# A change to a kernel

A Trainium2 kernel in Tile. Each change is traced through the code before it is run; then its result is given, and at the end why.

## The inputs

From the reference program:

~~~python
D_MODEL = 1024
BATCH = 1
SEQ = 1024
DEPTH = 1
D_MIX = D_MODEL
D_POOL = D_MIX // 2
POOL_WINDOWS = (2, 4, 8, 16)
N_POOL_GROUPS = len(POOL_WINDOWS)
POOL_GROUP = D_POOL // N_POOL_GROUPS
HEAD_DIM = 64
D_ATTN = D_MIX - D_POOL
N_HEADS = D_ATTN // HEAD_DIM
N_KV_HEADS = 2
GQA_GROUP = N_HEADS // N_KV_HEADS
D_KV = N_KV_HEADS * HEAD_DIM
WINDOW = 128
BLOCK = 128
IN_WIDTHS = (D_POOL, D_POOL, D_ATTN, D_KV, D_KV, D_ATTN)
D_IN = sum(IN_WIDTHS)
EPS = 1e-6
NEG_INF = -1e30
CHUNK = 64
Q_BLOCK = 128
H_FOX = 8
H_CHK = 8
W_FOX = H_FOX * HEAD_DIM
W_CHK = H_CHK * HEAD_DIM
LEFT_CHUNKS = 8
MAX_REL = 128
N_REL = 2 * MAX_REL + 1
N_BRANCH = 2
D_FF = 4 * D_MODEL
NEG = -1e30
N_IN = 3 * W_FOX + H_FOX + 3 * W_CHK + N_BRANCH * D_MODEL
SPLITS = tuple(np.cumsum([W_FOX, W_FOX, W_FOX, H_FOX, W_CHK, W_CHK, W_CHK]).tolist())
_drawn_inputs = setup_inputs
def setup_inputs(seed=0):
    out = dict(first_inputs(seed))
    for name, value in second_inputs(seed + 1).items():
        if name != "x":
            out[name + "_2"] = value
    return out
def setup_inputs(seed=0):
    import zlib
    import numpy as np
    out = dict(_drawn_inputs(seed))
    spreads = {}
    factors = {'attn_sinks': 5.432,
     'norm1_2': 8.0,
     'rel_bias_2': 3.264,
     'norm2_2': 3.597,
     'final_norm_2': 2.673}
    for name, (base, spread) in spreads.items():
        noise = np.random.default_rng([zlib.crc32(name.encode()), seed]).standard_normal(out[name].shape)
        drawn = base * np.exp(spread * noise) if base else spread * noise
        out[name] = __import__('jax').numpy.asarray(drawn.astype(out[name].dtype))
    for name, factor in factors.items():
        out[name] = (out[name] * factor).astype(out[name].dtype)
    return out
~~~

## The kernel

This version passes the check below. Parts that the changes do not touch are left out, as marked.

~~~python
import heapq
import math
from collections import deque
from contextlib import ExitStack
import concourse.bass as bass
import concourse.tile as tile
from concourse import mybir
from concourse.masks import make_identity
from concourse._compat import with_exitstack
F32 = mybir.dt.float32
F32R = mybir.dt.float32r
I32 = mybir.dt.int32
# ... lines 13 to 16 left out
D = 1024
# ... lines 18 to 22 left out
class Emit:
    def __init__(self, ctx, tc, a):
        self.tc, self.nc, self.a = tc, tc.nc, a
        pool = lambda n, b, **kw: ctx.enter_context(tc.tile_pool(name=n, bufs=b, **kw))
        self.cp = pool("const", 1)
        self.up = pool("half", NU)
        self.sp = pool("row", 6)
        self.st = pool("stat", 12)
        self.mmp = pool("mm", 2, space=PSUM)
        self.ssp = pool("ss", 1, space=PSUM)
        self.tp = pool("tp", 2, space=PSUM)
        self.op = pool("oo", 2, space=PSUM)
        self.t = 0.0
        self.seq = 0
        self.heap = []
        self.pending = {}
        self.streams = []
        self.dense, self.wide, self.turn = False, False, 0
    def at(self, dt, fn, tag=None):
        self.seq += 1
        heapq.heappush(self.heap, (self.t + dt, self.seq, fn, tag))
        if tag is not None:
            self.pending[tag] = (self.t + dt, self.seq)
    def _pop(self):
        _, q, fn, tag = heapq.heappop(self.heap)
# ... lines 48 to 50 left out
    def need(self, tag):
        while tag in self.pending:
            self._pop()
    def flush(self):
        while self.heap:
            self._pop()
# ... lines 57 to 62 left out
    def u(self, dt=F32, name="u"):
        return self.up.tile([128, 512], dt, name=name, tag="u")
    def row(self, name="r"):
        return self.sp.tile([128, 1040], F32, name=name, tag="r")
    def stat(self, n=4, name="st"):
        return self.st.tile([128, 8], F32, name=name, tag="st")
    def mmt(self):
        self.turn += 1
        if self.wide:
            pool, tag = ((self.mmp, "mm"), (self.op, "O"), (self.tp, "T"))[self.turn % 3]
            return pool.tile([128, 512], F32, name="mm" + tag, tag=tag)
        if self.dense and self.turn % 2:
            return self.op.tile([128, 512], F32, name="mmo", tag="O")
        return self.mmp.tile([128, 512], F32, name="mm", tag="mm")
    def mm(self, out, lhsT, rhs, start, stop, skip=False):
        self.nc.tensor.matmul(out=out, lhsT=lhsT, rhs=rhs, start=start, stop=stop, skip_group_check=skip)
        n = rhs.shape[-1]
        self.pe(max(106.0, n / 2.4 + 3))
# ... lines 81 to 83 left out
    def hi(self, out, in_):
        self.nc.scalar.copy(out, in_)
    def lo(self, out, in0, hi, eng=None):
        (eng or self.nc.vector).tensor_tensor(out=out, in0=in0, in1=hi.bitcast(F32), op=ALU.subtract)
    def rstd(self, ss, n=1):
# ... lines 89 to 93 left out
class Weights:
    def __init__(self, e):
        self.e, self.specs, self.raw, self.parts = e, [], {}, {}
        self.index, self.n_dma, self.n_split = {}, 0, 0
        self.ahead_split, self.ahead_dma = 1, 3
        self.boost = {}
        self.goal, self.next, self.gap = -1, 0.0, 2300.0
        e.streams.append(self)
    def add(self, name, halves):
        self.index[name] = len(self.specs)
        self.specs.append((name, halves))
# ... lines 105 to 107 left out
        tiles = []
        for src, k in self.specs[i][1]:
# ... lines 110 to 112 left out
        self.raw[i] = tiles
# ... lines 114 to 126 left out
    def want(self, i_split, i_dma, goal=-1):
        n = len(self.specs)
        while self.n_dma <= min(max(i_dma, i_split, goal), n - 1):
            self._dma()
        self.goal = max(self.goal, min(goal, n - 1))
        while self.n_split <= min(i_split, n - 1):
            self._split()
    def get(self, name, ahead=None, half=0):
        i = self.index[name]
        a = self.boost.get(half and (name, half) or name, self.ahead_split) if ahead is None else ahead
        self.want(i, i + max(a, self.ahead_dma), i + a)
        return self.parts[name]
    def pop(self, name):
        return self.parts.pop(name)
class Stream:
    def __init__(self, e, gap):
        self.e, self.steps, self.pos, self.goal, self.next, self.gap = e, [], 0, 0, 0.0, gap
        self.mark = {}
        e.streams.append(self)
    def add(self, fn, key=None):
        self.steps.append(fn)
        if key is not None:
            self.mark[key] = len(self.steps)
    def _one(self):
        fn, self.steps[self.pos] = self.steps[self.pos], None
        self.pos += 1
        fn()
    def tick(self):
        if self.pos < min(self.goal, len(self.steps)) and self.e.t >= self.next:
            self._one()
            self.next = self.e.t + self.gap
    def need(self, key, ahead):
        i = self.mark[key]
        while self.pos < i:
            self._one()
        self.goal = max(self.goal, i + ahead)
class Filler:
    def __init__(self, items):
        self.items = deque(items)
        self.left = sum(i[1] for i in items)
        self.done = set()
        self.cur = None
    def step(self):
        while True:
            if self.cur is None:
                if not self.items:
                    return None
                key, _, fn, *ready = self.items[0]
                if ready and not ready[0]():
                    return None
                self.items.popleft()
                self.cur = (key, fn())
            try:
                d = next(self.cur[1])
                self.left -= d
                return d
            except StopIteration:
                self.done.add(self.cur[0])
                self.cur = None
# ... lines 186 to 199 left out
def run(gen):
    for _ in gen:
        pass
class Group:
    def __init__(self, e, kind, h, G, needs=()):
        self.e, self.kind, self.h, self.G, self.needs = e, kind, h, G, needs
        self.qs = list(range(4 * G, 4 * G + 4))
# ... lines 207 to 212 left out
        if kind == "swa":
            banks = [(0, 2), (1, 3)] if G == 0 else [(4, 6), (3, 5, 7)]
        elif G == 0:
            banks = [(0,), (1, 3), (2,)]
        elif kind == "fox":
            banks = [(0,), (1,), (2,), (3,), (4,), (5, 7), (6,)]
        else:
            banks = [(3,), (4,), (2, 0), (5, 7), (1, 6)]
        self.banks = []
        for bank in banks:
# ... lines 223 to 228 left out
        self.tiles = [self.qs[0:2], self.qs[2:4]] if pair else [[i] for i in self.qs]
        self.pair = pair
        self.sb = {}
        self.ready = {}
        self.nb, self.na = len(self.banks), len(self.tiles)
@with_exitstack
def block_kernel(ctx: ExitStack, tc: tile.TileContext, a: dict):
    e = Emit(ctx, tc, a)
    nc = e.nc
    W = Weights(e)
    ctx.enter_context(tc.manual_schedule())
    V, ACT, POOL, SY = nc.vector, nc.scalar, nc.gpsimd, nc.sync
# ... lines 241 to 247 left out
    def rowhalf(w, kt, ch):
        return (w[kt * 128:(kt + 1) * 128, ch * 512:(ch + 1) * 512].unsqueeze(1), 1)
    W.add("k", colunit(w_in, 1536))
    W.add("v", colunit(w_in, 1664))
    W.add("q0", colunit(w_in, 1024))
    for c, n in FILL1:
        if c not in "oh":
            nm, c0 = {"a": ("ag", 1792), "q": ("q", 1024), "u": ("u", 0), "g": ("pg", 512)}[c]
            W.add(nm + n, colunit(w_in, c0 + 128 * int(n)))
    for ch in range(2):
        for j in range(4):
            W.add(f"wo{ch}{j}", [rowhalf(a["w_out"][0], kt, ch) for kt in (2 * j, 2 * j + 1)])
    W.add("va0", colunit(w_in2, 1024, 256))
    W.add("ka0", colunit(w_in2, 512))
    W.add("qa0", colunit(w_in2, 0))
    fill2 = []
    for p in range(8):
# ... lines 265 to 269 left out
        if p == 1:
            fill2.append(("va1", 1024 + 256, "v"))
        if p == 3:
            fill2.insert(len(fill2) - 2, ("vc0", 1544 + 1024, "v"))
        if p == 5:
            fill2.append(("vc1", 1544 + 1024 + 256, "v"))
        for j in range(2):
            fill2.append((f"g{2 * p + j}", 3080 + 128 * (2 * p + j), "g"))
    for name, c, kind in fill2:
        W.add(name, colunit(w_in2, c, 256 if kind == "v" else 128))
# ... lines 280 to 288 stand in the diff
        eng.dma_start(out=r[:, 0:D], in_=x_d[t * 128:(t + 1) * 128, :])
        return r
    gains = cp.tile([128, 3, 8], F32, name="gains")
    def load_gain(i, n):
        SY.dma_start(out=gains[:, i], in_=a[n][0].rearrange("(k p) -> p k", p=128))
    xr = {t: load_x(t, SY) for t in range(2)}
    W.want(-1, 0)
    load_gain(0, "norm_pre")
    xr.update({t: load_x(t, SY) for t in range(2, 4)})
    W.want(-1, 1)
    xr.update({t: load_x(t, SY) for t in range(4, 6)})
    W.want(-1, 2)
# ... lines 301 to 311 left out
    POOL.memset(e.mhalf, -0.5)
    def load_consts():
        load_gain(1, "norm1_2")
        load_gain(2, "norm2_2")
        SY.dma_start(out=sinks, in_=a["attn_sinks"].to_broadcast([128, 8]))
        SY.dma_start(out=dist, in_=a["c_dist"])
        SY.dma_start(out=ratio, in_=a["c_ratio"])
        SY.dma_start(out=pscale, in_=a["pool_scale"][0].rearrange("(k p) -> p k", p=128))
        SY.dma_start(out=fb[:, 0:8], in_=a["forget_bias_2"].to_broadcast([128, 8]))
# ... lines 321 to 324 left out
        POOL.affine_select(out=tri, in_=ones, pattern=[[1, 128]], compare_op=ALU.is_ge, fill=0.0, base=0, channel_multiplier=-1)
        V.tensor_scalar(out=pscale, in0=pscale, scalar1=0.5, scalar2=None, op0=ALU.mult)
        V.tensor_scalar(out=nsinks, in0=sinks, scalar1=-1.0, scalar2=None, op0=ALU.mult)
    def sumsq(src, acc):
        j = e.ssp.tile([128, 1024], F32, name="junk", tag="S")
        n = src.shape[-1]
        ACT.activation(j[:, 0:n], src, AF.Square, accum_out=acc)
# ... lines 332 to 334 left out
            ps = e.tp.tile([128, 512], F32, name="tp", tag="T")
# ... lines 336 to 341 left out
            def f(ps=ps, h=h, l=l, g=g):
                V.scalar_tensor_tensor(out=l, in0=ps, scalar=g, in1=h.bitcast(F32), op0=ALU.mult, op1=ALU.subtract)
# ... lines 344 to 346 left out
        for half in range(2):
            for k in range(KT):
                del hT[key, half, k]
    def g_T(name, half, key, evac, pop=False, ahead=None):
        parts = W.get(name, ahead, half)
        ps = e.mmt()
        for k in range(KT):
            wh, wl = parts[k // 4]
# ... lines 355 to 366 left out
        yield from g_T(name, 1, key, evac, pop=True)
# ... lines 368 to 375 left out
    def split(src, key=None, dt=0.0, store=None, eng=None):
        h, l = e.u(F32R, "sh"), e.u(F32R, "sl")
        e.at(dt, lambda: e.hi(h, src))
        e.at(dt + 600, lambda: e.lo(l, src, h, eng), key)
        return h, l
# ... lines 381 to 391 left out
                def f(q=q, r=r, hi_r=hi_r, lo_r=lo_r, sc=scales[j]):
                    V.scalar_tensor_tensor(out=q[lo_r], in0=ps[r], scalar=sc, in1=q[hi_r].bitcast(F32),
                                           op0=ALU.mult, op1=ALU.subtract)
# ... lines 395 to 419 left out
            def f(kh=kh, kl=kl, r=r, j=j):
                ACT.copy(kh[64:128], ps[r])
                V.tensor_tensor(out=kl[0:64], in0=ps[r], in1=kh[0:64].bitcast(F32), op=ALU.subtract)
# ... lines 423 to 428 left out
    def v_finish1(half):
        ps = e.tp.tile([128, 512], F32, name="tp", tag="T")
# ... lines 431 to 433 left out
        for j in range(2):
            v = e.u(F32R, "v")
            vv = v.rearrange("p (a d) -> p a d", d=128)
            src = ps[:, j * 256:(j + 1) * 256].rearrange("p (a d) -> p a d", d=64)
            ACT.copy(vv[:, :, 0:64], src)
            def f(vv=vv, src=src):
                V.tensor_tensor(out=vv[:, :, 64:128], in0=src, in1=vv[:, :, 0:64].bitcast(F32), op=ALU.subtract)
# ... lines 441 to 445 left out
    def g_V(kind, g, t, last):
        name = f"v{kind[0] if kind == 'chk' else 'a'}{g}"
        parts = W.get(name)
        half, c = t // 4, slice((t % 4) * 128, (t % 4) * 128 + 128)
        ps = e.mmt()
        for k in range(KT):
            wh, wl = parts[k // 2]
# ... lines 453 to 463 left out
        src = ps[:, 0:256].rearrange("p (a d) -> p a d", d=64)
        ACT.copy(vv[:, :, 0:64], src)
        def f():
            V.tensor_tensor(out=vv[:, :, 64:128], in0=src, in1=vv[:, :, 0:64].bitcast(F32), op=ALU.subtract)
# ... lines 468 to 473 left out
    cb, cT = {}, [None]
# ... lines 475 to 483 left out
        POOL.affine_select(out=d[:, w - 128:w], in_=d[:, w - 128:w], pattern=[[-1, 128]], compare_op=ALU.is_ge,
                           fill=NEG, base=0, channel_multiplier=1)
# ... lines 486 to 488 left out
    def att_A(g, n):
        ps = e.ssp.tile([128, 1024], F32, name="S", tag="S")
        todo = [att_S(g, i, ps, 512 * (i % 2) if g.pair else 0) for i in g.tiles[n]]
        t = 100
        for w, f1, f2, f3, i in todo:
# ... lines 494 to 496 left out
            t3 = t + w * 0.83 + 400
# ... lines 498 to 500 left out
    def att_S(g, i, ps, off):
# ... lines 502 to 514 left out
        for half in range(2):
            lo, hi = max(k0, 512 * half), min(k1, 512 * half + 512)
# ... lines 517 to 523 left out
        src = ps[:, k0 + off:k1 + off]
# ... lines 525 to 552 left out
        def f3():
# ... lines 554 to 568 left out
        for kb, qs, o in entries:
# ... lines 570 to 580 left out
        ps = e.tp.tile([128, 512], F32, name="tp", tag="T")
        entries, w = g.banks[n]
        for kb, qs, o in entries:
# ... lines 584 to 597 left out
    def o_done(g):
# ... lines 599 to 602 left out
        dst = OT[kind, p, G]
        tmp = e.u(name="otmp")
        O = g.O
# ... lines 606 to 615 left out
    def steps(groups):
        prev = None
        for g in list(groups) + [None]:
# ... lines 619 to 622 left out
            while ia < na or ib < nb:
                if ib >= nb or (ia < na and ia * nb <= ib * na * 1.25):
                    order.append(("A", ia))
                    ia += 1
                else:
                    order.append(("B", ib))
                    ib += 1
            for w, n in order:
                if w == "A":
                    yield (g.needs if n == 0 else ()), est["S"]
                    att_A(g, n)
                else:
                    t = max([prev.ready[i] for _, qs, _ in prev.banks[n][0] for i in qs] + [est["T"][0]])
                    if n == 2:
                        t = max(t, est["O"][0])
                    yield (), t
                    att_B(prev, n)
            prev = g
        while pts:
            yield (), e.t + 1500
            att_PV()
    def weave(groups, filler, keep):
        n = sum(g.na + g.nb for g in groups) + 2
        for needs, t in steps(groups):
            t0 = e.t
            filler.ensure(needs)
# ... lines 649 to 654 stand in the diff
            sumsq(xt, ss[:, j:j + 1])
        else:
            jn = e.up.tile([128, 1024], mybir.dt.bfloat16, name="junk", tag="u")
            V.scalar_tensor_tensor(out=jn, in0=xt, scalar=1.0, in1=xt, op0=ALU.mult, op1=ALU.mult,
                                   accum_out=ss[:, j:j + 1])
    def prep_scale(r, j, t, eng):
        xt = xr[t][:, 0:D]
        if eng is ACT:
            ACT.activation(xt, xt, AF.Copy, scale=r[:, j:j + 1])
        else:
            V.tensor_scalar(out=xt, in0=xt, scalar1=r[:, j:j + 1], scalar2=None, op0=ALU.mult)
    def transpose_quarter(half, qd, xs, gi, key):
        c = slice(256 * qd, 256 * qd + 256)
        bank = {}
        def some(kk, js):
            if kk not in bank:
                bank[kk] = (e.tp if kk % 2 else e.op).tile([128, 512], F32, name="tq", tag="T" if kk % 2 else "O")
            for k2 in range(2):
                for j in js:
                    k = 2 * kk + k2
                    e.tr(bank[kk][:, 256 * k2 + 128 * j:256 * k2 + 128 * j + 128],
# ... lines 676 to 678 left out
        yield 872.0
        for kk in range(4):
            some(kk, (1,))
            ps = bank[kk]
            for k2 in range(2):
# ... lines 684 to 688 left out
                src = ps[:, 256 * k2:256 * k2 + 256]
                ACT.activation(h[:, c], src, AF.Copy, scale=g)
                def f(h=h, l=l, g=g, src=src):
                    V.scalar_tensor_tensor(out=l[:, c], in0=src, scalar=g, in1=h[:, c].bitcast(F32),
                                           op0=ALU.mult, op1=ALU.subtract)
                e.at(300, f, (key, half, k) if qd else (key, half, k, 0))
            yield 436.0
    def g_Tq(name, half, qd, key, ps):
        parts = W.get(name)
        c2 = slice(256 * qd, 256 * qd + 256)
        for k in range(KT):
            wh, wl = parts[k // 4]
# ... lines 701 to 707 left out
    def interleave(main, side, start, every):
        side, n = side(), 0
        for _ in main:
            t = start()
            if side is not None and t is not None and e.t >= t:
                n += 1
                if n % every == 0:
                    try:
                        next(side)
                    except StopIteration:
                        side = None
        if side is not None:
            run(side)
# ... lines 721 to 738 left out
    for _ in range(2):
        next(kq)
    prep_scale(r2, 0, 2, V)
    for _ in range(3):
# ... lines 743 to 751 left out
    for _ in range(4):
# ... lines 753 to 760 left out
    for _ in range(2):
# ... lines 762 to 775 left out
        SY.dma_start(out=r.rearrange("p (g f) -> p g f", g=4), in_=a["pool_w"][0].rearrange("g p f -> p g f"))
# ... lines 777 to 791 left out
    def pool_sums(g):
        src = ut.pop(g)
# ... lines 794 to 800 left out
        V.tensor_tensor(out=cur[:, 16:32], in0=cur[:, 16:32], in1=ratio[:, 16 * g:16 * g + 16], op=ALU.mult)
        V.scalar_tensor_tensor(out=cur[:, 16:1040], in0=cur[:, 16:1040], scalar=1.0 / w, in1=src[:, 16:1040],
                               op0=ALU.mult, op1=ALU.subtract)
        for half in range(2):
# ... lines 805 to 808 left out
        for half in halves:
# ... lines 810 to 812 left out
            ps = e.tp.tile([128, 512], F32, name="tp", tag="T")
# ... lines 814 to 820 left out
            def f(ps=ps, sg=sg, y=y):
                V.scalar_tensor_tensor(out=y, in0=ps, scalar=pscale[:, g:g + 1], in1=sg, op0=ALU.mult, op1=ALU.mult)
# ... lines 823 to 845 left out
    items = [fill1[c](int(n)) for c, n in FILL1]
# ... lines 847 to 852 left out
    def n_group(ps, lhs, half, t, wparts, kts, ch=None):
        c = slice((t % 4) * 128, (t % 4) * 128 + 128)
        n = len(kts)
        for i, k in enumerate(kts):
            h, l = lhs[k, half]
            wh, wl = wparts[k]
            e.mm(ps, h[:, c], wh, i == 0, False)
            e.mm(ps, h[:, c], wl, False, False)
            e.mm(ps, l[:, c], wh, False, i == n - 1)
            yield 650.0
    gpost = [e.u(name="gp") for _ in range(2)]
    for j in range(2):
        SY.dma_start(out=gpost[j], in_=a["norm_post"][:, 512 * j:512 * j + 512].to_broadcast([128, 512]))
    y0, ssy = {}, {}
    wo_order = [4, 5, 6, 0, 1, 2, 7, 3]
    def out1(ch, ts):
        if ch not in wo:
            wo.clear()
            wp = wo[ch] = {}
            for j in range(4):
                parts = W.get(f"wo{ch}{j}", 3 - j)
                wp[2 * j], wp[2 * j + 1] = parts
                W.pop(f"wo{ch}{j}")
        wp = wo[ch]
        base = W.index[f"wo{ch}3"]
# ... lines 878 to 896 left out
    def out1_evac(ch, t, ps):
# ... lines 898 to 901 left out
        ss = ssy[t]
# ... lines 903 to 907 left out
        xt = x1t.pop(t)
# ... lines 909 to 918 left out
        def f3():
# ... lines 920 to 932 left out
    fl = Filler(items)
# ... lines 934 to 951 left out
    def load_f():
        r = e.u(name="wr")
        SY.dma_start(out=r[:, 0:64].rearrange("p (k f) -> p k f", k=8),
                     in_=w_in2[:, 1536:1544].rearrange("(k p) f -> p k f", p=128))
        ws = [e.u(F32R, "wf") for _ in range(2)]
# ... lines 957 to 969 left out
        ps = e.mmt()
# ... lines 971 to 981 left out
    def decay():
        fps = e.tp.tile([128, 512], F32, name="tp", tag="T")
# ... lines 984 to 1003 left out
        def f3():
# ... lines 1005 to 1009 left out
            cps = e.tp.tile([128, 512], F32, name="tp", tag="T")
# ... lines 1011 to 1028 left out
        cb[h] = [e.u(name="cb") for _ in range(2)]
# ... lines 1030 to 1045 left out
    for _ in range(6):
# ... lines 1047 to 1051 left out
        SY.dma_start(out=r[0:8, 127:383], in_=a["rel_rev"][:, 0:256])
        V.tensor_copy(r[0:8, 0:127], r[0:8, 127:128].to_broadcast([8, 127]))
        SY.dma_start(out=a["e_d"], in_=r[0:8, 0:383])
# ... lines 1055 to 1058 left out
        SY.dma_start(out=b[:, 384:640],
                     in_=a["k_d"][h, 127:127 + 382 * 128].rearrange("(q c) -> q c", c=382)[:, 0:256])
# ... lines 1061 to 1088 left out
    items = []
# ... lines 1090 to 1107 left out
    fl = Filler(items)
# ... lines 1109 to 1122 left out
    weave(groups, fl, 21000.0)
    oT = {}
    orow = {}
    def oa_load(p, G):
        orow[p, G] = e.u(name="oa")
        SY.dma_start(out=orow[p, G], in_=a["o_d"][p, G])
    def o_split():
        for half in range(2):
            for p in range(4):
                e.at(4000 + 2000 * (4 * half + p), lambda half=half, p=p: oT.__setitem__(
                    (p, half), split(orow.pop((p, half)), ("o", p, half))), ("os", p, half))
                oa_load(p, half)
    o_split()
    W.ahead_split = 1
    while fl.step() is not None:
        pass
    e.flush()
    drop_h("h1")
    for half in range(2):
        for p in range(4):
            oT[4 + p, half] = ob.pop((p, half))
    e.dense = True
    gt, mT = {}, {}
    def g_load(j):
        for half in range(2):
# ... lines 1148 to 1159 stand in the diff
                    ps = e.mmt()
                    wh, wl = parts[b]
                    for k in range(4):
                        c = slice(k * 128, k * 128 + 128)
                        e.need(("o", 4 * b + k, half))
                        h, l = oT[4 * b + k, half]
                        e.mm(ps, wh[:, c], h, k == 0, False)
                        e.mm(ps, wh[:, c], l, False, False)
                        e.mm(ps, wl[:, c], h, False, k == 3)
                        yield 650.0
                    g = gt.pop((b, j, half))
                    e.at(50, lambda ps=ps, g=g: V.scalar_tensor_tensor(out=g, in0=g, scalar=1.0, in1=ps,
                                                                       op0=ALU.add, op1=ALU.mult))
# ... lines 1173 to 1219 stand in the diff
                r = e.rstd(ss[:, 2:3])
                xs = e.row("xs")
                for j in range(2):
                    V.tensor_scalar(out=xs[:, 512 * j:512 * j + 512], in0=x2[t, j], scalar1=r, scalar2=None, op0=ALU.mult)
                xs2[t] = xs
                def f4():
# ... lines 1226 to 1285 stand in the diff
            for n, c in (("b1", 2 * q), ("b2", 2 * q + 1)):
                for s in range(2):
                    r = e.u(name="wr")
                    SY.dma_start(out=r.rearrange("p (k f) -> p k f", k=4),
                                 in_=w_up[s * 512:(s + 1) * 512, c * 128:(c + 1) * 128].rearrange("(k p) f -> p k f", p=128))
                    F.raw[q, n, s] = r
        F.source(ld, *((q, n, i) for n in ("b1", "b2") for i in range(2)))
    B11, B21, B12, B22 = ("b1", 0), ("b1", 1), ("b2", 0), ("b2", 1)
    def up_steps(qs):
        sp = lambda q, b, i, last: F.split((q, *b), (q, i), last)
        cm = lambda q, d, x, y: F.comb((q, *d), (q, *x), (q, *y), SUB)
        T3 = ("t3", 0)
        for q in qs:
            sp(q, B11, 1, False)
        for q in qs:
            sp(q, B21, 2, False)
            cm(q, T3, B12, B22), cm(q, B12, B12, B11), cm(q, B11, B22, B12), cm(q, B21, B21, B11)
        for b, i in ((B21, 4), (B12, 5), (B11, 6), (T3, 7), (B22, 3)):
            for q in qs:
                sp(q, b, i, True)
    def up_steps1(q):
        sp = lambda q, b, i, last: F.split((q, *b), (q, i), last)
        cm = lambda d, x, y: F.comb((q, *d), (q, *x), (q, *y), SUB)
        T3 = ("t3", 0)
        if q < 16:
            sp(q, B11, 1, False)
        if q > N0:
            sp(q - 1, B22, 3, True), sp(q - 1, B21, 4, True)
        if q < 16:
            sp(q, B21, 2, False)
            cm(T3, B12, B22), cm(B12, B12, B11), cm(B11, B22, B12)
            sp(q, B11, 6, False), sp(q, B12, 5, True)
            cm(B21, B21, B11)
            F.step(lambda: F.raw.pop((q, *B11)))
            sp(q, T3, 7, True)
    up_steps(range(N0))
    for q in range(N0, 17):
        up_steps1(q)
    n_up = len(F.s.steps)
    ANAME = {1: "11", 2: "12", 3: "s4", 4: "22", 5: "s1", 6: "s2", 7: "s3"}
    def a_load(q, i):
        r = e.u(name="ha")
        SY.dma_start(out=r, in_=hid_d[q, i])
        F.raw[q, "a", i] = r
    def w_load(q, n, j, ch):
# ... lines 1331 to 1363 stand in the diff
        HA[key, k] = (h, l)
        e.at(dt, lambda: e.hi(h, r))
        e.at(dt + 650, lambda: e.lo(l, r, h, eng), ("A", key, k))
    def tr4(half, k, ps=None):
        if ps is None:
            ps = e.tp.tile([128, 512], F32, name="tp", tag="T")
        for j in range(4):
            e.tr(ps[:, j * 128:(j + 1) * 128], xs2[4 * half + j][:, k * 128:(k + 1) * 128], ident)
        return ps
    def prep0():
        for t in range(4):
            e.need(("xs2", t))
        for k in range(KT):
            ps = tr4(0, k)
            key = ("11", k) if k < 4 else ("12", k - 4)
            r = HR[key] = e.u(name="hr")
            h, l = HA[key] = e.u(F32R, "hh"), e.u(F32R, "hl")
            g = gains[:, 2, k:k + 1]
            e.at(50, lambda ps=ps, h=h, g=g: ACT.activation(h, ps, AF.Copy, scale=g))
            e.at(650, lambda ps=ps, r=r, g=g: ACT.activation(r, ps, AF.Copy, scale=g))
            e.at(800, lambda ps=ps, h=h, l=l, g=g: V.scalar_tensor_tensor(
                out=l, in0=ps, scalar=g, in1=h.bitcast(F32), op0=ALU.mult, op1=SUB), ("A", *key))
            yield 436.0
        for t in range(4):
            xs2.pop(t)
    def prep1():
        for t in range(4, 8):
            e.need(("xs2", t))
        for k in range(4):
            if k > 1:
                e.need(("s2", k - 2))
            two = e.ssp.tile([128, 1024], F32, name="S", tag="S") if k % 2 else None
            p21, p22 = (tr4(1, k + 4 * j, None if two is None else two[:, 512 * j:512 * j + 512]) for j in range(2))
            g1, g2 = gains[:, 2, k:k + 1], gains[:, 2, k + 4:k + 5]
            r11, r12 = HR.pop(("11", k)), HR.pop(("12", k))
            x21, s1, s3, s2 = (e.u(name="hr") for _ in range(4))
            h, l = HA["22", k] = e.u(F32R, "hh"), e.u(F32R, "hl")
            stt = lambda out, ps, g, y, op: V.scalar_tensor_tensor(out=out, in0=ps, scalar=g, in1=y, op0=ALU.mult, op1=op)
            e.at(50, lambda p22=p22, h=h, g2=g2: ACT.activation(h, p22, AF.Copy, scale=g2))
            e.at(50, lambda p21=p21, x21=x21, g1=g1: ACT.activation(x21, p21, AF.Copy, scale=g1))
            e.at(800, lambda p21=p21, s3=s3, g1=g1, r11=r11: stt(s3, p21, g1, r11, SUB))
            e.at(1500, lambda p22=p22, s1=s1, g2=g2, x21=x21: stt(s1, p22, g2, x21, ADD))
            e.at(2200, lambda p22=p22, l=l, g2=g2, h=h: stt(l, p22, g2, h.bitcast(F32), SUB), ("A", "22", k))
            e.at(2900, lambda p22=p22, s2=s2, g2=g2, s3=s3: stt(s2, p22, g2, s3, ADD), ("s2", k))
            asplit("s1", k, s1, 2400, POOL)
            asplit("s3", k, s3, 4500, POOL)
            asplit("s2", k, s2, 5500, V)
            e.at(12000 + 1000 * k, lambda r12=r12, s2=s2: V.tensor_tensor(out=r12, in0=r12, in1=s2, op=SUB))
            asplit("s4", k, r12, 14000 + 1000 * k, POOL)
            yield 872.0
        for t in range(4, 8):
            xs2.pop(t)
    def prod(ps, q, i, first=True, ahead=11):
        wh, wl = F.take((q, i), ahead)
        for k in range(4):
            e.need(("A", ANAME[i], k))
# ... lines 1420 to 1429 left out
    def relu2(c, src, q, n, dt=650):
        def f():
            ACT.activation(c, src, AF.Relu)
            ACT.activation(c, c, AF.Square)
            hs[q, n] = c
            if len([1 for x in hs if x[0] == q]) == 4:
                due[0] = max(e.t + 4000, due[0] + 9000)
                e.at(due[0] - e.t, lambda: sums(q))
        e.at(dt, f)
    def sums(q):
        h11, h12, h21, h22 = (hs.pop((q, n)) for n in ("11", "12", "21", "22"))
        s1, s3 = e.u(name="hc"), e.u(name="hc")
        V.tensor_tensor(out=s3, in0=h21, in1=h11, op=SUB)
        V.tensor_tensor(out=s1, in0=h21, in1=h22, op=ADD)
        store(q, 1, h11), store(q, 4, h22), store(q, 5, s1), store(q, 7, s3)
        s2 = h21
        def f():
            V.tensor_tensor(out=s2, in0=h22, in1=s3, op=ADD)
            s4 = e.u(name="hc")
            V.tensor_tensor(out=s4, in0=h12, in1=s2, op=SUB)
            store(q, 2, h12), store(q, 6, s2), store(q, 3, s4)
# ... lines 1451 to 1453 left out
    def vadd(out, ps, sb):
        V.tensor_tensor(out=out, in0=ps, in1=sb, op=ADD)
    def up_first():
        qs = range(N0)
# ... lines 1458 to 1483 left out
            def f(q=q, ps=ps):
                u3 = e.u(name="u3")
                vadd(u3, ps, st[1, q])
                c = st.pop((4, q))
                V.tensor_tensor(out=c, in0=c, in1=u3, op=ADD)
                relu2(c, c, q, "21", 1900)
                V.tensor_tensor(out=u3, in0=st[5, q], in1=u3, op=ADD)
                relu2(u3, u3, q, "22", 3000)
                V.tensor_tensor(out=st[1, q], in0=st[1, q], in1=st.pop((5, q)), op=ADD)
# ... lines 1493 to 1496 left out
            def f(q=q, ps=ps):
                c = st.pop((1, q))
                vadd(c, ps, c)
                relu2(c, c, q, "12")
            e.at(50, f)
    def up_pairs(q0):
# ... lines 1503 to 1506 left out
        def total(q, ps, n, name):
            c = st.pop((n, q))
            vadd(c, ps, c)
            relu2(c, c, q, name, 750)
        for q in range(q0, 17):
            if q == 14:
                F.look = 20
            ahead = 11 if q < 14 else 20
            if q < 16:
                X[q] = e.mmt()
                yield from prod(X[q], q, 1, True, ahead)
                e.at(50, lambda q=q: keep(1, q, X[q]), ("p1", q))
            if q > q0:
                p = q - 1
                e.need(("c22", p))
                yield from prod(Vb[p], p, 3, False, ahead)
                e.at(50, lambda p=p: total(p, Vb.pop(p), 2, "12"))
                e.need(("u3", p))
                yield from prod(X[p], p, 4, False, ahead)
                e.at(50, lambda p=p: relu2(e.u(name="hc"), X.pop(p), p, "21", 0))
            if q < 16:
                Y = e.mmt()
                yield from prod(Y, q, 2, True, ahead)
                e.need(("p1", q))
                e.at(50, lambda q=q, Y=Y: total(q, Y, 1, "11"))
                yield from prod(X[q], q, 6, False, ahead)
                e.at(50, lambda q=q: keep(2, q, X[q]), ("u2", q))
                Vb[q] = e.mmt()
                yield from prod(Vb[q], q, 5, True, ahead)
                e.need(("u2", q))
# ... lines 1537 to 1545 stand in the diff
    run(up_pairs(N0))
    HA.clear()
    acc = {}
    gfin = e.row("gf")
    SY.dma_start(out=gfin[:, 0:D], in_=a["final_norm_2"].unsqueeze(0).to_broadcast([128, D]))
    def x_load(n, t):
# ... lines 1552 to 1583 stand in the diff
            ssf[t] = e.stat(name="ss3")
        xgf[t, ch] = x
        sumsq(x, ssf[t][:, n:n + 1])
    def finish(i, t):
        if i == 2:
            e.at(800, lambda: square(t, 0, acc.pop(("11", t)), 0))
            e.at(2500, lambda: gain(t, 0))
        elif i == 4:
            e.at(800, lambda: square(t + 4, 0, acc.pop(("21", t)), 0))
            e.at(2500, lambda: gain(t + 4, 0))
        elif i == 5:
            e.at(800, lambda: square(t + 4, 1, acc.pop(("22", t)), 1))
            e.at(1700, lambda: root(t + 4))
            e.at(4600, lambda: last(t + 4))
        elif i == 3:
            def f():
                square(t, 1, acc.pop(("12", t)), 1)
                if t == 3:
                    gain(t, 1)
            e.at(800, f)
            e.at(1700, lambda: root(t))
            e.at(4300 if t < 3 else 2000, lambda: last(t, t == 3))
    def gain(row, ch):
        y = e.u(name="xg")
        V.tensor_tensor(out=y, in0=xgf[row, ch], in1=gfin[:, 512 * ch:512 * ch + 512], op=ALU.mult)
        xgf[row, ch] = y
    rsf = {}
    def root(row):
        ss = ssf.pop(row)
        POOL.tensor_tensor(out=ss[:, 2:3], in0=ss[:, 0:1], in1=ss[:, 1:2], op=ADD)
        rsf[row] = e.rstd(ss[:, 2:3])
    def last(row, tail=False):
# ... lines 1616 to 1623 left out
        for ch in (1, 0):
# ... lines 1625 to 1660 left out
~~~

## The check

Each version is built for the chip and then run in the instruction-level simulator with its race detector on. The run must end, and the outputs must be finite and agree with the reference within bounds. A version can fail by a data race, a semaphore race, a deadlock, NaN or inf, wrong values, a read of memory that it has not written, or a refusal by the build. The simulator fills memory that was never written with NaN and refuses most reads of bytes that still belong to an earlier tile. Tile gives a tile its slot at its first write; tiles of one tag take their slots in the order in which the code first writes them, while other ready work may be reordered; a deadlock over slots is found when the kernel is built. The race detector takes semaphore waits and drains, with what follows from them, as order. Queue order serves between TensorE's matmuls and transposes, except in the row-tile case below; on another engine it does not order a compute instruction's write after an earlier compute instruction's read, whatever the distance. It also counts as data races, when nothing orders them, two engines on one PSUM bank and 32-partition quadrant, reads included; two matmuls from different row tiles of one tiling mode into one bank and quadrant; and two Pool instructions in which different Q7 cores both read or both write the same 16 partitions, the cores being counted from each operand's start partition. A wait on an engine's compute instruction covers its earlier compute instructions. Most reads of SBUF or PSUM bytes last written under another tensor's name are refused, padding included.

## Change 1, to the kernel above

~~~diff
--- before.py
+++ after.py
@@ -280,9 +280,6 @@
     for j in range(8):
         wa, wb = a["w_branch_a_2"][0], a["w_branch_b_2"][0]
         W.add(f"ab{j}", [(w[:, j * 128:(j + 1) * 128].rearrange("(k p) f -> p k f", p=128), 4) for w in (wa, wb)])
-    for ch in range(2):
-        for j in range(4):
-            W.add(f"wp{ch}{j}", [rowhalf(a["w_out_2"][0], kt, ch) for kt in (2 * j, 2 * j + 1)])
     cp = e.cp
     def load_x(t, eng):
         r = e.row("x")
@@ -649,6 +646,103 @@
             filler.until(e, t)
             filler.pump((filler.left - keep) / max(n, 1) - (e.t - t0))
             n -= 1
+    class Feed:
+        def __init__(self):
+            self.s = Stream(e, 1500.0)
+            self.raw, self.parts = {}, {}
+            self.loads, self.loaded, self.n_lo = [], 0, 0
+            self.req, self.look, self.of, self.late = [], 5, {}, []
+            self.ready = lambda key: None
+        def source(self, fn, *keys):
+            for k in keys:
+                self.of[k] = len(self.loads) + 1
+            self.loads.append(fn)
+        def step(self, fn, *keys, mark=None):
+            n = max([self.req[-1] if self.req else 0] + [self.of.get(k, 0) for k in keys])
+            self.req.append(n)
+            i = len(self.req) - 1
+            def f():
+                self.load(0, self.req[min(i + self.look, len(self.req) - 1)])
+                n = len(self.late)
+                fn()
+                for _ in range(n):
+                    self.late.pop(0)()
+            self.s.add(f, mark)
+        def load(self, lo, hi):
+            while self.loaded < min(hi, len(self.loads)):
+                self.loads[self.loaded]()
+                self.loaded += 1
+        def ahead(self, n):
+            self.s.goal = max(self.s.goal, n)
+        def split(self, src, dst, last, on_dve=0):
+            def f():
+                self.ready(src)
+                r = self.raw.pop(src) if last else self.raw[src]
+                h, l = e.u(F32R, "fh"), e.u(F32R, "fl")
+                e.hi(h, r)
+                self.n_lo += 1
+                eng = V if self.n_lo * on_dve % 14 < on_dve else POOL
+                self.late.append(lambda: e.lo(l, r, h, eng))
+                self.parts[dst] = (h, l)
+            self.step(f, src, mark=dst)
+        def flush(self, n=0):
+            while len(self.late) > n:
+                self.late.pop(0)()
+        def take(self, key, ahead):
+            self.s.need(key, ahead)
+            self.flush()
+            return self.parts.pop(key)
+        def comb(self, dst, x, y, op, eng=V):
+            def f():
+                if dst not in self.raw:
+                    self.raw[dst] = e.u(name="cb")
+                eng.tensor_tensor(out=self.raw[dst], in0=self.raw[x], in1=self.raw[y], op=op)
+            self.step(f, x, y)
+    ADD, SUB = ALU.add, ALU.subtract
+    ORDER = (1, 6, 7, 4, 2, 5, 3)
+    GOES = {1: "11", 6: "12", 7: "22", 4: "21", 2: "11", 5: "22", 3: "12"}
+    def row_steps(F, qs, more=None):
+        if more is not None:
+            for i in ORDER:
+                for q in qs:
+                    fn, *keys = more(q, i)
+                    F.source(fn, *keys)
+        def sp(q, n, i, last=True):
+            F.split((q, "a", i), (q, "a", i), True, 5)
+            F.split((q, "w", n), (q, "w", i), last, 5)
+        def cm(q, d, x, y):
+            F.comb((q, "w", d), (q, "w", x), (q, "w", y), SUB)
+        for q in qs:
+            sp(q, "11", 1, False)
+        for q in qs:
+            cm(q, "t3", "12", "22"), cm(q, "12", "12", "11"), cm(q, "11", "22", "12"), sp(q, "11", 6, False)
+        for q in qs:
+            sp(q, "t3", 7)
+        for q in qs:
+            cm(q, "11", "21", "11"), sp(q, "11", 4)
+        for i, n in ((2, "21"), (5, "12"), (3, "22")):
+            for q in qs:
+                sp(q, n, i)
+    banks = {}
+    def row_prod(F, i, qs, ahead, gather):
+        for q in qs:
+            F.s.need((q, "w", i), ahead)
+        F.flush()
+        ops = [(F.parts.pop((q, "a", i)), F.parts.pop((q, "w", i))) for q in qs]
+        go_on = i in (6, 7, 4, 3)
+        for t in range(4):
+            tc_ = slice(t * 128, t * 128 + 128)
+            if go_on:
+                e.need(("bank", t))
+            else:
+                banks[t] = e.mmt()
+            ps = banks[t]
+            for j, ((h, l), (wh, wl)) in enumerate(ops):
+                e.mm(ps, h[:, tc_], wh, j == 0 and not go_on, False, go_on)
+                e.mm(ps, h[:, tc_], wl, False, False, go_on)
+                e.mm(ps, l[:, tc_], wh, False, j == len(ops) - 1, go_on)
+                yield 650.0
+            e.at(50, lambda t=t, ps=ps: gather(i, t, ps), ("bank", t))
     def prep_sum(ss, j, t, eng):
         xt = xr[t][:, 0:D]
         if eng is ACT:
@@ -1148,12 +1242,39 @@
             for b in range(2):
                 gt[b, j, half] = e.u(name="gl")
                 SY.dma_start(out=gt[b, j, half], in_=a["g_d"][8 * b + j, half])
+    FO = Feed()
+    FO.look = 8
+    def wo2(q, n, j, ch):
+        r = e.u(name="wr")
+        SY.dma_start(out=r, in_=a["w_out_2"][0][(4 * j + q) * 128:(4 * j + q + 1) * 128, ch * 512:ch * 512 + 512])
+        FO.raw[q, "w", n] = r
+    MORE = {1: (("11", 0, 0),), 6: (("12", 0, 1), ("22", 1, 1)), 4: (("21", 1, 0),)}
+    def out_more(q, i):
+        ws = MORE.get(i, ())
+        return (lambda: [wo2(q, *x) for x in ws], *((q, "w", x[0]) for x in ws))
+    row_steps(FO, range(4), out_more)
+    FO.ready = lambda key: e.need(("ms", key[0])) if key[1] == "a" and key[2] > 1 else None
+    def m_sums(q):
+        m11, m12, m21, m22 = mT.pop((q, 1)), mT.pop((q + 4, 1)), mT.pop((q, 0)), mT.pop((q + 4, 0))
+        s2, s3, s4 = (e.u(name="ms") for _ in range(3))
+        V.tensor_tensor(out=s3, in0=m21, in1=m11, op=SUB)
+        V.tensor_tensor(out=m21, in0=m21, in1=m22, op=ADD)
+        V.tensor_tensor(out=s2, in0=m22, in1=s3, op=ADD)
+        V.tensor_tensor(out=s4, in0=m12, in1=s2, op=SUB)
+        for i, x in {2: m12, 3: s4, 4: m22, 5: m21, 6: s2, 7: s3}.items():
+            FO.raw[q, "a", i] = x
     def merge():
         g_load(0)
         for j in range(8):
             if j < 7:
                 g_load(j + 1)
-            parts = W.get(f"ab{j}", 1 if j < 5 else 4)
+            parts = W.get(f"ab{j}", 1)
+            if j == 5:
+                for q in range(4):
+                    FO.raw[q, "a", 1] = mT[q, 1]
+                FO.load(0, 8)
+            if j > 5:
+                FO.ahead(8 * (j - 5))
             for half in range(2):
                 ps2 = []
                 for b in range(2):
@@ -1173,47 +1294,41 @@
                     ps2.append(g)
                 ga, gb = ps2
                 e.at(800, lambda ga=ga, gb=gb: V.tensor_tensor(out=ga, in0=ga, in1=gb, op=ALU.add))
-                mT[j, half] = split(ga, ("m", j, half), 1600.0)
+                mT[j, half] = ga
+            if j >= 4:
+                e.at(1800, lambda q=j - 4: m_sums(q), ("ms", j - 4))
             W.pop(f"ab{j}")
     run(merge())
     oT.clear()
     x2, ss2, xs2, xs2_t = {}, {}, {}, {}
     x2_d = nc.dram_tensor("x2_d", (S, D), F32).ap()
     hid_d = nc.dram_tensor("hid_d", (16, 8, 128, 512), F32).ap()
-    def x2_load(ch, t):
+    def out2():
+        for n, i in enumerate(ORDER):
+            if n < 4:
+                for t in range(4):
+                    x2_load(i, t)
+            if n >= 4:
+                F.load(0, n - 3)
+                F.ahead(6 * (n - 4))
+            e.wide = i not in (5, 3)
+            yield from row_prod(FO, i, range(4), 16, out2_gather)
+    def x2_load(i, t):
+        t, ch = where(i, t)
         x2[t, ch] = e.u(name="x2")
         SY.dma_start(out=x2[t, ch], in_=a["x1_d"][t * 128:(t + 1) * 128, ch * 512:(ch + 1) * 512])
-    def out2(ch):
-        wp = {}
-        for t in range(2):
-            x2_load(ch, t)
-        for j in range(4):
-            parts = W.get(f"wp{ch}{j}", 3 - j)
-            wp[2 * j], wp[2 * j + 1] = parts
-            W.pop(f"wp{ch}{j}")
-        base = W.index[f"wp{ch}3"]
-        for t in range(8):
-            if t + 2 < 8:
-                x2_load(ch, t + 2)
-            W.want(0, base + min(5, (t + 1) // 2 + 1), base + min(4 if ch == 0 else 3, (t + 2) // 2))
-            if ch == 1 and t >= 3:
-                F.load(0, min(N0, t - 2))
-                F.ahead(6 * min(N0, t - 3))
-            for k in range(8):
-                e.need(("m", k, t // 4))
-            ps = e.mmt()
-            yield from n_group(ps, mT, t // 4, t, wp, range(8))
-            out2_evac(ch, t, ps)
-            if t == 3 and ch == 1:
-                for k in range(8):
-                    del mT[k, 0]
-    def out2_evac(ch, t, ps):
+    def where(i, t):
+        return t + 4 * (GOES[i][0] == "1"), int(GOES[i][1]) - 1
+    def out2_gather(i, t, ps):
+        t, ch = where(i, t)
         xt = x2[t, ch]
+        V.scalar_tensor_tensor(out=xt, in0=ps, scalar=0.5, in1=xt, op0=ALU.mult, op1=ALU.add)
+        if i not in (4, 2, 5, 3):
+            return
         if ch == 0:
             ss2[t] = e.stat(name="ss2")
         ss = ss2[t]
-        e.at(50, lambda: V.scalar_tensor_tensor(out=xt, in0=ps, scalar=0.5, in1=xt, op0=ALU.mult, op1=ALU.add))
-        e.at(800, lambda: sumsq(xt, ss[:, ch:ch + 1]))
+        e.at(750, lambda: sumsq(xt, ss[:, ch:ch + 1]))
         if ch == 1:
             def f3():
                 POOL.tensor_tensor(out=ss[:, 2:3], in0=ss[:, 0:1], in1=ss[:, 1:2], op=ALU.add)
@@ -1226,60 +1341,9 @@
                     for j in range(2):
                         SY.dma_start(out=x2_d[t * 128:(t + 1) * 128, 512 * j:512 * j + 512], in_=x2.pop((t, j)))
                 e.at(2500, f4)
-            e.at(1700, f3, ("xs2", t))
-            xs2_t[t] = e.t + 4500
-    class Feed:
-        def __init__(self):
-            self.s = Stream(e, 1500.0)
-            self.raw, self.parts = {}, {}
-            self.loads, self.loaded, self.n_lo = [], 0, 0
-            self.req, self.look, self.of, self.late = [], 5, {}, []
-        def source(self, fn, *keys):
-            for k in keys:
-                self.of[k] = len(self.loads) + 1
-            self.loads.append(fn)
-        def step(self, fn, *keys, mark=None):
-            n = max([self.req[-1] if self.req else 0] + [self.of.get(k, 0) for k in keys])
-            self.req.append(n)
-            i = len(self.req) - 1
-            def f():
-                self.load(0, self.req[min(i + self.look, len(self.req) - 1)])
-                n = len(self.late)
-                fn()
-                for _ in range(n):
-                    self.late.pop(0)()
-            self.s.add(f, mark)
-        def load(self, lo, hi):
-            while self.loaded < min(hi, len(self.loads)):
-                self.loads[self.loaded]()
-                self.loaded += 1
-        def ahead(self, n):
-            self.s.goal = max(self.s.goal, n)
-        def split(self, src, dst, last, on_dve=0):
-            def f():
-                r = self.raw.pop(src) if last else self.raw[src]
-                h, l = e.u(F32R, "fh"), e.u(F32R, "fl")
-                e.hi(h, r)
-                self.n_lo += 1
-                eng = V if self.n_lo * on_dve % 14 < on_dve else POOL
-                self.late.append(lambda: e.lo(l, r, h, eng))
-                self.parts[dst] = (h, l)
-            self.step(f, src, mark=dst)
-        def flush(self, n=0):
-            while len(self.late) > n:
-                self.late.pop(0)()
-        def take(self, key, ahead):
-            self.s.need(key, ahead)
-            self.flush()
-            return self.parts.pop(key)
-        def comb(self, dst, x, y, op, eng=V):
-            def f():
-                if dst not in self.raw:
-                    self.raw[dst] = e.u(name="cb")
-                eng.tensor_tensor(out=self.raw[dst], in0=self.raw[x], in1=self.raw[y], op=op)
-            self.step(f, x, y)
+            e.at(1650, f3, ("xs2", t))
+            xs2_t[t] = e.t + 4450
     F = Feed()
-    ADD, SUB = ALU.add, ALU.subtract
     N0 = 3
     for q in range(16):
         def ld(q=q):
@@ -1331,33 +1395,12 @@
         r = e.u(name="wr")
         SY.dma_start(out=r, in_=w_down[(2 * q + j) * 128:(2 * q + j + 1) * 128, ch * 512:(ch + 1) * 512])
         F.raw[q, "w", n] = r
-    ORDER = (1, 6, 7, 4, 2, 5, 3)
-    def down_steps(c):
-        qs = range(4 * c, 4 * c + 4)
-        src = lambda q, i, *w: F.source(lambda: (a_load(q, i), *(w_load(q, *x) for x in w)), (q, "a", i),
-                                        *((q, "w", x[0]) for x in w))
-        more = {1: (("11", 0, 0),), 6: (("12", 0, 1), ("22", 1, 1)), 4: (("21", 1, 0),)}
-        for i in ORDER:
-            for q in qs:
-                src(q, i, *more.get(i, ()))
-        def sp(q, n, i, last=True):
-            F.split((q, "a", i), (q, "a", i), True, 5)
-            F.split((q, "w", n), (q, "w", i), last, 5)
-        def cm(q, d, x, y):
-            F.comb((q, "w", d), (q, "w", x), (q, "w", y), SUB)
-        for q in qs:
-            sp(q, "11", 1, False)
-        for q in qs:
-            cm(q, "t3", "12", "22"), cm(q, "12", "12", "11"), cm(q, "11", "22", "12"), sp(q, "11", 6, False)
-        for q in qs:
-            sp(q, "t3", 7)
-        for q in qs:
-            cm(q, "11", "21", "11"), sp(q, "11", 4)
-        for i, n in ((2, "21"), (5, "12"), (3, "22")):
-            for q in qs:
-                sp(q, n, i)
+    MORE = {1: (("11", 0, 0),), 6: (("12", 0, 1), ("22", 1, 1)), 4: (("21", 1, 0),)}
+    def down_more(q, i):
+        ws = MORE.get(i, ())
+        return (lambda: (a_load(q, i), *(w_load(q, *x) for x in ws)), (q, "a", i), *((q, "w", x[0]) for x in ws))
     for c in range(4):
-        down_steps(c)
+        row_steps(F, range(4 * c, 4 * c + 4), down_more)
     HA, HR = {}, {}
     def asplit(key, k, r, dt, eng):
         h, l = e.u(F32R, "hh"), e.u(F32R, "hl")
@@ -1537,9 +1580,7 @@
                 yield from prod(X[q], q, 7, False, ahead)
                 e.at(50, lambda q=q: keep(3, q, X[q]), ("u3", q))
                 e.at(750, lambda q=q: total(q, Vb[q], 3, "22"), ("c22", q))
-    run(out2(0))
-    interleave(out2(1), prep0, lambda: xs2_t.get(3), 2)
-    mT.clear()
+    interleave(out2(), prep0, lambda: xs2_t.get(3), 2)
     interleave(up_first(), prep1, lambda: xs2_t[7], 4)
     e.wide = True
     F.look = 11
@@ -1552,32 +1593,14 @@
         row, ch = {"11": (t, 0), "12": (t, 1), "21": (t + 4, 0), "22": (t + 4, 1)}[n]
         g = acc[n, t] = e.u(name="x2")
         SY.dma_start(out=g, in_=x2_d[row * 128:(row + 1) * 128, 512 * ch:512 * ch + 512])
-    banks = {}
-    GOES = {1: "11", 6: "12", 7: "22", 4: "21", 2: "11", 5: "22", 3: "12"}
     def down_prod(c, i):
-        qs = range(4 * c, 4 * c + 4)
         F.s.gap, F.look = (800.0, 20) if c < 3 else (600.0, 24)
-        for q in qs:
-            F.s.need((q, "w", i), 20 if c < 3 else 40)
-        F.flush()
-        ops = [(F.parts.pop((q, "a", i)), F.parts.pop((q, "w", i))) for q in qs]
-        go_on = i in (6, 7, 4, 3)
-        for t in range(4):
-            tc_ = slice(t * 128, t * 128 + 128)
-            if go_on:
-                e.need(("bank", t))
-            else:
-                banks[t] = e.mmt()
-            ps = banks[t]
-            for j, ((h, l), (wh, wl)) in enumerate(ops):
-                e.mm(ps, h[:, tc_], wh, j == 0 and not go_on, False, go_on)
-                e.mm(ps, h[:, tc_], wl, False, False, go_on)
-                e.mm(ps, l[:, tc_], wh, False, j == 3, go_on)
-                yield 650.0
+        def gather(i, t, ps):
             g = acc[GOES[i], t]
-            e.at(50, lambda ps=ps, g=g: vadd(g, ps, g), ("bank", t))
+            vadd(g, ps, g)
             if c == 3:
                 finish(i, t)
+        yield from row_prod(F, i, range(4 * c, 4 * c + 4), 20 if c < 3 else 40, gather)
     ssf, xgf = {}, {}
     def square(t, ch, x, n):
         if t not in ssf:
~~~

### Trace

1. Hunks in order.
 - The `wp` weights leave stream `W`.
 - `Feed`, `row_steps` and `row_prod` move up. `Feed` gains `ready`. All of them use tag "u" and the PSUM tags mm, O and T.
 - `merge` keeps `mT` as raw fp32. It adds `FO`, `wo2` and `m_sums`, with three new "u" tiles per q.
 - `out2` becomes seven products of four row tiles each. It preloads `x2` by quadrant and sets `e.wide`.
 - `out2_evac` becomes `out2_gather`, which runs from the heap. The delays become 750 and 1650.
 - `down_steps` and `down_prod` are expressed through the shared helpers.
 - `run(out2(0))` plus `interleave(out2(1), prep0, ..., 2)` becomes one `interleave(out2(), prep0, ..., 2)`.

2. Is the algebra right? `m_sums` gives s3 = m21-m11, s1 = m21+m22, s2 = m22+s3 and s4 = m12-s2. The weights give t3 = B12-B22, T1 = B12-B11, T2 = B22-T1, then B21-T2. Bank content runs P1, then +P6 (U2), +P7 (both factors negated), +P4 (with -T4), giving C11, C12, C22 and C21. P2 adds to C11, P5 to C22, and P5+P3 to C12. `where` sends row block "1" to tokens t+4, matching `m11 = mT[q,1]`. The values agree.

3. Does `m_sums(0)` pop `mT[0,1]` before j = 5 reads it? It is queued with `e.at(1800, ...)` after the last matmul of j = 4. Then come `g_load(6)` and `W.get`, then `FO.raw[q,"a",1] = mT[q,1]`. No printed call between them advances `e.t`, so the entry is still pending. The body of `_split` is not shown.

4. Does `m21` change before its other readers? s3 reads it before the in-place add, both on V and both tracked by Tile. `raw[q,"a",5]` is meant to hold the new value. `m11` is only read. `ready` waits on `("ms", q)`. At j = 7 the goal of 16 steps reaches q = 1 at most, whose sums were queued after j = 5.

5. PSUM accumulation. P1 starts each bank with `j == 0 and not go_on`. P6, P7 and P4 add with start False, after `e.need(("bank", t))` has emitted the DVE read. Each of the four tiles has its own bank, so no start clears another tile's bits. P5 is written with `wide` False and `dense` True: two O tiles and two mm tiles. Tag T is left for `prep0`.

6. Is `xs2_t[7]` set when `up_first` asks for it? The gather is queued 50 ns after the last matmul. The first product's three matmuls advance `e.t` by 650 ns, past that entry. The body of `prod` is partly unseen, but its matmuls go through `e.mm`.

7. "u" slots. At the end of `merge`, 16 `mT` tiles replace 32. Against that stand up to 12 sums, 12 weight tiles and the first splits. `NU` is not shown, so no total can be formed.

8. Row slots: `self.sp = pool("row", 6)`, tag "r". `xs = e.row("xs")` makes eight of them, one per token row. Rows 0 to 3 stay live until `prep0` has transposed them, since every k reads all four. Rows 4 and 5 take the last two slots. Row 6 can be written only after xs of row 0 is released, which is after `prep0`'s k = 7.

9. When was row 6 written before? In the old `out2(1)` each t has 8 yields of 650 ns. Counting yields from row 3's evacuation, `xs2_t[3]` is +4500 ns, about yield 7. With `every` = 2, k = 0 runs near yield 8 and k = 7 near yield 22. Row 6 is evacuated at yield 24, and its `f3` comes 1700 ns later. So `prep0` was all emitted first.

10. The new schedule. Row 3 gets its second half from P5, t = 3. Only P3 remains, and each t there has 4 yields (`len(ops)` is 4), 16 in all.
 - `xs2_t[3]` is set after P3's first matmul, 216 ns on, so it is 216 + 4450, about 4666 ns after P5. Yield 7 stands at 4550 ns, short of that, so n = 1 at yield 8.
 - k = 0 is at yield 9, k = 1 at 11, k = 2 at 13, k = 3 at 15.
 - Row 4's products end at yield 4, row 5's at 8, row 6's at 12. Row 6's `f3` is due about 216 + 1650 = 1866 ns after yield 12.
 - k = 2 adds 436 ns and yields 13 and 14 add 1300 ns, so `f3` is emitted close to k = 3. k = 4 to 7 are emitted later, by `run(side)`.

11. Does the late `prep0` close a cycle? Row 6's `V.tensor_scalar(out=xs...)` waits for row 0's slot, hence for PE's k = 7 transposes. `tr4` takes `e.tp` tiles, tag T with two slots. k = 5 reuses the slot of k = 3, which needs k = 3's readers, among them the V instruction queued with `e.at(800, ... out=l, in0=ps ...)`. That lands behind row 6's `tensor_scalar` in V's stream. Should k = 3's read land ahead, the reads of k = 4 and k = 5 still land behind it, and k = 6 and k = 7 need those slots. V waits for PE, and PE waits for V. The Trainium skill's PSUM page says VectorE's queue is strict FIFO, so V cannot pass the blocked write on the chip.

12. Could the builder reorder the V work? The kernel enters `tc.manual_schedule()`, whose treatment of ready work is not visible. If it kept looking past a blocked first write, the cycle would open. With emission order kept, it stands. Other row tiles still live would only worsen it.

13. Remaining places. `row_prod` in `down_prod` passes ahead 20 or 40 and stop at `len(ops) - 1` = 3, as before. `down_more` yields the same sources in the same order. `e.wide` is False when `out2` ends, which `up_first` had before. `n_group` stays for `out1`.

14. Weighing. Algebra, banks and sum ordering hold. The one fault found is eight `xs` rows in six slots, with `prep0` only half emitted when the seventh is written. It does not depend on data, and would be met as a slot deadlock at build. The doubt is in the unseen scheduling mode and hidden lines. The forecast is a deadlock.

Verdict before the run: it deadlocks (chance of passing: 30 in 100).

### Result

The version deadlocked.

~~~text
DeadlockException: Deadlock detected!
Tile xs_12310 (needed by I-12311, InstTensorScalarPtr from kernel.py::1338) is waiting for a slot of tag 'r' of pool 'row' (bufs=6); all of that tag's slots are held by xs_12095, xs_12135, xs_12169, xs_12200, xs_12227, xs_12263.
Tile tp_12328 (needed by I-12329, InstMatmult from kernel.py::82) is waiting for a slot of tag 'T' of pool 'tp' (bufs=2); all of that tag's slots are held by tp_12288, tp_12316.
If the tiles on a line above must be live at the same time, raise bufs= for their tag or give some of them another tag.
  line 1680, in kernel: with _tile.TileContext(nc) as tc:
~~~

## Trying a fix

Steps 8 to 11 found this: `xs_12310`, the seventh row of tag 'r', meets six live `xs` tiles, while `tp_12328` waits on `tp_12288` and `tp_12316`. Rows 6 and 7 must be scaled only after `prep0` has emitted its last transposes.

~~~diff
--- before.py
+++ after.py
@@ -1302,4 +1302,5 @@
     oT.clear()
     x2, ss2, xs2, xs2_t = {}, {}, {}, {}
+    xs_held = []
     x2_d = nc.dram_tensor("x2_d", (S, D), F32).ap()
     hid_d = nc.dram_tensor("hid_d", (16, 8, 128, 512), F32).ap()
@@ -1342,5 +1343,8 @@
                         SY.dma_start(out=x2_d[t * 128:(t + 1) * 128, 512 * j:512 * j + 512], in_=x2.pop((t, j)))
                 e.at(2500, f4)
-            e.at(1650, f3, ("xs2", t))
+            if t > 5 and 0 in xs2:
+                xs_held.append((t, f3))
+            else:
+                e.at(1650, f3, ("xs2", t))
             xs2_t[t] = e.t + 4450
     F = Feed()
@@ -1430,4 +1434,7 @@
         for t in range(4):
             xs2.pop(t)
+        for n, (t, f3) in enumerate(xs_held):
+            e.at(1000 + 650 * n, f3, ("xs2", t))
+        xs_held.clear()
     def prep1():
         for t in range(4, 8):
~~~

Rows 6 and 7 now enter V's stream only after all of `prep0`'s transposes and the reads that free their T slots, so row 0's slot can be released. Both tags are queued before `prep1` needs them. The `x2` tiles of those rows live a little longer on tag "u", whose count `NU` is unseen, and the stopped build may have hidden another fault. Neither seems likely enough to outweigh the closed cycle. Chance of passing: 77 in 100.

The patched version passed the check.

The run confirms that holding rows 6 and 7 opens the cycle and that no second fault was hidden that this check would find; it does not isolate a hunk, and the patched version was not run on a chip. The patch cures the fault. "must be scaled only after `prep0` has emitted its last transposes" is too strict: by the code, it would suffice that the reads of k = 4 and k = 5, which free the T slots for k = 6 and 7, are queued ahead. Some overlap of row scaling with `prep0` is given up.

## Why change 1 failed

With emission order kept, a first write may wait for a slot only if everything that must release it can run without an instruction queued behind that write. The slot order comes from Tile, which gives slots at the first write, and the kernel enters `tc.manual_schedule()`, under which V's instructions kept the order as emitted.

Before the change, `out2(1)` spent eight yields per row, so k = 7 came near yield 22, ahead of row 6's evacuation at yield 24.

On a chip. The build stops while the instructions are being ordered, so no program exists and nothing reaches a chip.

The trace in hindsight. The forecast was right. Steps 8 to 11 decided it, and the message shows both waits, on "r" and on "T". The exact k rests on the left-out body of `_pop`, which may change the `e.t` seen by the gather. The message confirms one held T tile numbered below `xs_12310` and one above, but not which k they carry. Step 12's doubt is settled: the order as emitted did not open the cycle. Step 7 could form no total for "u"; the patched version's pass settles that for the check. Step 3 leaned on the unseen `_split`.

To carry over. When a producer loop is reshaped so that it makes fewer yields per result, recount how far the interleaved consumer has been emitted when the pool's next slot is first written. With emission order kept, if a read that must release the slot needs, directly or through the slots of another tag, an instruction queued behind this write on its engine, the slots form a cycle.
